# A change to a kernel

A Trainium2 kernel in Tile. Each change is traced through the code before it is run; then its result is given, and at the end why.

## The inputs

From the reference program:

~~~python
D_MODEL = 1024
BATCH = 1
SEQ = 256
DEPTH = 2
DEC_BATCH = 8
DEC_SEQ = 4
PAST_LEN = 2048
PAGE_SIZE = 128
N_MIXERS = 2
N_LRU_LAYERS = (DEPTH + 1) // 2
N_CONF_LAYERS = DEPTH // 2
D_RNN = (D_MODEL * 5) // 4
N_RNN_HEADS = 10
RNN_HEAD_DIM = D_RNN // N_RNN_HEADS
LRU_CONV_W = 4
LRU_C = 8.0
D_CONF = D_MODEL
CONF_CONV_W = 31
N_PEER_HEADS = 8
N_KEYS = 128
N_EXPERTS = N_KEYS * N_KEYS
D_KEY = 256
HALF_KEY = D_KEY // 2
TOPK_HALF = 16
TOPK = 16
PEER_BLOCK = 256
DEEPNORM_ALPHA = (2 * DEPTH) ** 0.25
DEEPNORM_BETA = (8 * DEPTH) ** -0.25
LN_EPS = 1e-5
kernel_name = "hybrid_rglru_conformer_peer_step"
~~~

The reference program's inputs, by name, type and shape:

~~~text
x_prompt: float32 [1, 256, 1024]
x_sample: float32 [8, 4, 1024]
state_lru_h: float32 [1, 8, 1280]
state_lru_conv: float32 [1, 8, 3, 1280]
state_conf_conv: float32 [1, 8, 30, 1024]
c_prompt: float32 [1, 1024]
c_sample: float32 [8, 1024]
w_ada: float32 [2, 1024, 6144]
b_ada: float32 [2, 6144]
ln_mix_g: float32 [2, 1024]
ln_mix_b: float32 [2, 1024]
ln_ffn_g: float32 [2, 1024]
ln_ffn_b: float32 [2, 1024]
lru_w_in: float32 [1, 1024, 2560]
lru_conv_w: float32 [1, 4, 1280]
lru_conv_b: float32 [1, 1280]
lru_w_a: float32 [1, 10, 128, 128]
lru_b_a: float32 [1, 1280]
lru_w_i: float32 [1, 10, 128, 128]
lru_b_i: float32 [1, 1280]
lru_lambda: float32 [1, 1280]
lru_w_out: float32 [1, 1280, 1024]
conf_w_pw1: float32 [1, 1024, 2048]
conf_b_pw1: float32 [1, 2048]
conf_dw_w: float32 [1, 31, 1024]
conf_dw_b: float32 [1, 1024]
conf_ln_g: float32 [1, 1024]
conf_ln_b: float32 [1, 1024]
conf_w_pw2: float32 [1, 1024, 1024]
conf_b_pw2: float32 [1, 1024]
peer_w_q: float32 [2, 1024, 2048]
peer_keys: float32 [2, 8, 2, 128, 128]
peer_u: float32 [2, 16384, 1024]
peer_v: float32 [2, 16384, 1024]
~~~

## The kernel

This version passes the check below. Parts that the changes do not touch are left out, as marked.

~~~python
# ... lines 1 to 5 stand in the diff
F32 = mybir.dt.float32
F32R = mybir.dt.float32r
F16 = mybir.dt.float16
I32 = mybir.dt.int32
U32 = mybir.dt.uint32
AF = mybir.ActivationFunctionType
ALU = mybir.AluOpType
PSUM = bass.MemoryType.PSUM
AX = mybir.AxisListType
# ... lines 15 to 20 stand in the diff
NL = 4
DR = 1280
HR = 10
NE = 16384
ALPHA = float(4 ** 0.25)
# ... lines 26 to 39 left out
RING = 82
# ... lines 41 to 43 left out
WS = 36
WP = 288
WU = WP + NB * WS
# ... lines 47 to 49 left out
LL = 1
IL = (1, 1)
IA = (1, 3, 5, 7)
CC = 1
TS = [[[], []], [[], [(0, 4)]], [[], [(0, 4), (1, 4)]]] + [[[], [(k - 2, 4), (k - 1, 4)]] for k in range(3, 7)] + [[[], [(5, 4), (6, 8)]]]
# ... lines 55 to 61 stand in the diff
FA = [2, 2, 2, 2]
FB = [9,10,8,7]
FD = 1
LA = 4
G4C = 11
# ... lines 67 to 78 left out
VD = 2
FT = (3, 5, 7)
PM = 0
VO = (0, 2, 4, 6, 1, 3, 5, 7)
RH = 3
# ... lines 84 to 91 stand in the diff
CHUNKS = [(0, J1), (J1, J2), (J2, 128)]
def _fm(a):
    a = np.asarray(a)
    c = a.shape[-1]
    a = a.reshape(-1, c // 128, 128)
    return a.transpose(2, 0, 1).reshape(128, -1)
def pack(inp):
    g = {k: np.asarray(v) for k, v in inp.items()}
    cc = np.ascontiguousarray
    out = {}
    tok = np.concatenate([g["x_prompt"].reshape(NP, D), g["x_sample"].reshape(NS, D)], 0)
    out["xT"] = cc(tok.T.reshape(KT, 128, N).transpose(1, 0, 2))
    c = np.concatenate([g["c_prompt"], g["c_sample"]], 0)
    out["cT"] = cc(c.T.reshape(KT, 128, 9).transpose(1, 0, 2))
    out["wada"] = cc(g["w_ada"].reshape(2, 4, 2, 128, 12, 512).transpose(0, 4, 1, 3, 2, 5))
    dwq = np.zeros((32, 8, 4, 32), np.float32)
    dwq[:31] = g["conf_dw_w"][0].reshape(31, 8, 4, 32)
    dwq = dwq.reshape(8, 4, 8, 4, 32).transpose(1, 4, 2, 0, 3)
    parts = {
# ... lines 111 to 117 left out
        "h0": cc(g["state_lru_h"][0].reshape(NB, HR, 128).transpose(2, 1, 0)).reshape(128, -1),
        "conv0": cc(g["state_lru_conv"][0].reshape(NB, 3, HR, 128).transpose(3, 2, 0, 1)).reshape(128, -1),
    }
    out["fv"] = cc(np.concatenate([parts[n] for n, _ in FV_SPEC], 1))
    cv = np.zeros((128, KT, NB, WS), np.float32)
    cv[..., :30] = g["state_conf_conv"][0].reshape(NB, 30, KT, 128).transpose(3, 2, 0, 1)
    out["cconv0"] = cv
    def blocks(w):
# ... lines 126 to 128 left out
    out["w0"] = cc(np.concatenate([blocks(g["lru_w_in"][0]), blocks(g["lru_w_out"][0])], 0))
    out["w1"] = cc(np.concatenate([blocks(g["conf_w_pw1"][0]).reshape(2, 8, 128, 8, 128).transpose(
        1, 0, 2, 3, 4).reshape(16, 128, 8, 128), blocks(g["conf_w_pw2"][0])], 0))
    out["wq"] = cc(np.stack([blocks(g["peer_w_q"][l]) for l in range(2)]))
    out["wg"] = cc(np.stack([g["lru_w_a"][0], g["lru_w_i"][0]]).transpose(2, 1, 0, 3))
    out["keys"] = cc(g["peer_keys"].reshape(2, 16, 128, 128).transpose(0, 3, 1, 2))
    u = g["peer_u"]
# ... lines 136 to 148 stand in the diff
    c16[:, 128:384] = np.repeat(np.arange(128), 2)
    c16[:, 384:640] = np.repeat(np.array(START), 16)
    c16[:, 640:896] = np.repeat(np.array([0] + ROWLEN[:15]), 16)
    c16[:, 896:] = np.repeat(np.arange(16), 16)
    out["c16"] = c16
    return out
OUTS = {"yT": ((128, KT, N), "float32"), "hT": ((128, HR, 9), "float32"), "lcT": ((128, HR, 27), "float32"),
        "ccT": ((128, KT, WU - NP), "float32")}
def unpack(r):
    y = np.asarray(r["yT"]).transpose(2, 1, 0).reshape(N, D)
    h = np.asarray(r["hT"]).transpose(2, 1, 0).reshape(9, DR)
    lc = np.asarray(r["lcT"]).transpose(2, 1, 0).reshape(9, 3, DR)
    w = np.asarray(r["ccT"])
    ws = w[:, :, WP - NP:].reshape(128, KT, NB, WS)[..., 4:34]
    cv = np.concatenate([w[:, :, None, :30], ws], 2).transpose(2, 3, 1, 0).reshape(9, 30, D)
    cc = np.ascontiguousarray
    return (cc(y[:NP]).reshape(1, NP, D), cc(y[NP:]).reshape(NB, NL, D),
            cc(h[:1]).reshape(1, 1, DR), cc(lc[:1]).reshape(1, 1, 3, DR), cc(cv[:1]).reshape(1, 1, 30, D),
            cc(h[1:]).reshape(1, NB, DR), cc(lc[1:]).reshape(1, NB, 3, DR), cc(cv[1:]).reshape(1, NB, 30, D))
# ... lines 168 to 170 left out
def interleave(gens):
    gens = list(gens)
    while gens:
        gens = [g for g in gens if next(g, "end") != "end"]
class Stream:
# ... lines 176 to 181 left out
        self.raw = {}
        self.hl = {}
    def _load(self):
# ... lines 185 to 187 left out
        r = K.sp.tile([128, 1024], F32, name="raw", tag="raw", bufs=RAWB)
        src, idx = self.items[i][:2]
        nc.sync.dma_start(r, src[idx])
        self.raw[i] = r
    def _split(self):
# ... lines 193 to 195 left out
        while self.load_n <= min(i + RAWB - 1, len(self.items) - 1):
            self._load()
        r = self.raw.pop(i)
# ... lines 199 to 201 left out
        h = K.sp.tile([128, 8, 128], F32R, name="wh", tag="wh", bufs=3)
        lo = K.sp.tile([128, 8, 128], F32R, name="wl", tag="wl", bufs=3)
        hf, lf = h.rearrange("p a b -> p (a b)"), lo.rearrange("p a b -> p (a b)")
        nc.scalar.copy(hf, r)
        nc.vector.tensor_sub(lf, r, hf.bitcast(F32))
        self.hl[i] = (h, lo)
    def ahead(self, n):
        while self.split_n < min(self.use_n + n, len(self.items)):
            self._split()
    def next(self, src, idx, look=2):
        i = self.use_n
        self.use_n += 1
        assert self.items[i][0] is src and self.items[i][1] == idx, (i, self.items[i][1], idx)
        while self.split_n <= min(i + look, len(self.items) - 1):
            self._split()
        return self.hl.pop(i)
def peer_order():
    order = [("u", j) for j in range(RING)]
    u, v = RING, 0
    while v < 128:
# ... lines 222 to 227 left out
class Kern:
    def __init__(self, tc, A, dbg=None):
        self.tc, self.nc, self.A, self.dbg = tc, tc.nc, A, dbg or {}
    def build(self, stop=None):
        tc, nc, A = self.tc, self.nc, self.A
        with ExitStack() as ctx:
            self.cp = ctx.enter_context(tc.tile_pool(name="cp", bufs=1))
            self.sp = ctx.enter_context(tc.tile_pool(name="sp", bufs=1))
            self.ps = ctx.enter_context(tc.tile_pool(name="ps", bufs=1, space=PSUM))
            self.dp = ctx.enter_context(tc.tile_pool(name="dp", bufs=1, space=bass.MemoryType.DRAM))
            ctx.enter_context(tc.manual_schedule())
            self.setup()
            for l in range(2):
                self.l = l
                with tc.tile_pool(name=f"mx{l}", bufs=1) as self.bp:
                    self.g4b = (6, G4C)[l]
                    self.qb = 1
                    self.fvt = self.bp.tile([128, NFV - NFL], F32, name="fvt")
                    if l:
                        nc.gpsimd.dma_start(self.fvt, A["fv"][:, NFL:])
                    else:
                        nc.sync.dma_start(self.fvt[:, :30], A["fv"][:, NFL:NFL + 30])
                    if l == 0:
# ... lines 251 to 255 left out
                        nc.sync.dma_start(self.fvt[:, 30:], A["fv"][:, NFL + 30:])
                    if l == 0:
                        self.lru()
                    else:
                        self.conf()
                    if stop == ("mix", l):
# ... lines 262 to 268 stand in the diff
                if stop == ("peer", l):
                    nc.sync.dma_start(A["yT"], self.x)
                    break
    def fv(self, name, i=None, n=1):
        o, c = FVO[name]
        t, o = (self.fvl, o) if o < NFL else (self.fvt, o - NFL)
        if i is None:
            return t[:, o:o + c]
# ... lines 277 to 287 stand in the diff
        self.c16 = cp.tile([128, 1152], F16, name="c16")
        self.ident16 = self.c16[:, :128]
        self.iota2 = self.c16[:, 128:384].rearrange("p (n t) -> p n t", t=2)
        self.thr = self.c16[:, 384:640].rearrange("p (a r) -> p a r", r=16)
        self.dst = self.c16[:, 640:896].rearrange("p (a r) -> p a r", r=16)
        self.io16 = self.c16[:, 896:1152].rearrange("p (a r) -> p a r", r=16)
        nc.gpsimd.dma_start(self.x, A["xT"])
        self.epst = cp.tile([128, 16], F32, name="eps")
        nc.vector.memset(self.epst[:, 0:1], EPS)
        nc.vector.memset(self.epst[:, 1:2], EPS / ALPHA ** 2)
        self.mod = [cp.tile([128, 48, 9], F32, name=f"mod{l}") for l in range(2)]
        self.aH = cp.tile([128, KT, N], F32R, name="aH")
        self.aL = cp.tile([128, KT, N], F32R, name="aL")
        items = [(A["w0"], i, i not in SPLIT0 and i < 20) for i in range(30)]
        for l in range(2):
            if l == 1:
                items += [(A["w1"], i, False) for i in range(24)]
            items += [(A["wq"][l], i, False) for i in range(16)]
            self_ut, self_vt = A["ut"][l], A["vt"][l]
# ... lines 307 to 311 left out
    def wnext(self, look=2):
        src, idx = self.items[self.si][:2]
        self.si += 1
        return self.stream.next(src, idx, look)
    def ada_setup(self):
        nc, A = self.nc, self.A
        cT = self.bp.tile([128, KT, 9], F32, name="cT")
        nc.sync.dma_start(cT, A["cT"])
        self.cS = self.cp.tile([128, KT, 32], F32, name="cS")
# ... lines 321 to 323 left out
        nc.vector.scalar_tensor_tensor(t, t, 1.0, cT, op0=ALU.add, op1=ALU.mult)
        nc.vector.tensor_scalar(self.cS[:, :, :9], t, 0.5, None, op0=ALU.mult)
    def ada(self, parts, look, eng=None, pre=()):
        nc, A = self.nc, self.A
# ... lines 328 to 336 left out
        tiles = []
        def load(i):
            l, b, _, _, _, kp, g, _, _ = jobs[i]
            if i < len(pre):
                w = pre[i]
            else:
                w = self.bp.tile([128, 2, 512], F32, name="adaw", tag="g4k", bufs=self.g4b)
            eng.dma_start(w, A["wada"][l, 4 * b + g, kp])
# ... lines 345 to 350 left out
        for i, (l, b, k0, k1, q, kp, g, st, sp) in enumerate(jobs):
            if st and q == 0:
                pt = self.ps.tile([128, 512], F32, name="adap", tag="g", bufs=2)
            if i + look < len(jobs):
                load(i + look)
            w = tiles.pop(0)
            for kk in range(2):
                nc.tensor.matmul(pt[32 * q:32 * q + 32], self.cS[:, 2 * kp + kk, :], w[:, kk],
                                 start=st and kk == 0, stop=sp and kk == 1,
                                 skip_group_check=True)
            if sp and q == 3:
                if l:
                    yield 0
                sb = self.bp.tile([128, 512], F32, name="adas", tag="g4k", bufs=self.g4b)
                nc.scalar.copy(sb, pt)
# ... lines 366 to 371 left out
    def ada_end(self, l, b, k0, sb, half=False):
        nc, ps = self.nc, self.ps
# ... lines 374 to 383 left out
        for j0, j1 in ((8, 16), (32, 40)):
# ... lines 385 to 393 left out
    def modulate(self, l, hm):
# ... lines 395 to 397 left out
        for k0 in range(0, KT, 2):
# ... lines 399 to 403 left out
            nc.vector.tensor_mul(ts, self.x[:, k0:k0 + 2, NP:].rearrange("p k (b l) -> p k b l", l=NL),
                                 m[:, sc + k0:sc + k0 + 2, 1:9][:, :, :, None].to_broadcast([128, 2, NB, NL]))
            nc.vector.tensor_add(ts, ts,
                                 m[:, sh + k0:sh + k0 + 2, 1:9][:, :, :, None].to_broadcast([128, 2, NB, NL]))
    def mm3(self, pt, w, k_list, ah, al, n0, n1, first, last):
        nc = self.nc
        h, lo = w
        for i, (kb, ka) in enumerate(k_list):
            f = first and i == 0
            e = last and i == len(k_list) - 1
            nc.tensor.matmul(pt, h[:, kb], ah[:, ka, n0:n1], start=f, stop=False)
            nc.tensor.matmul(pt, h[:, kb], al[:, ka, n0:n1], start=False, stop=False)
            nc.tensor.matmul(pt, lo[:, kb], ah[:, ka, n0:n1], start=False, stop=e)
    def proj(self, act=None, tag="mm"):
        pt = self.ps.tile([128, N], F32, name="prj", tag=tag, bufs=2 if tag == "mm" else 4)
# ... lines 419 to 422 left out
        else:
            self.mm3(pt, w, [(k, k) for k in range(KT)], self.aH, self.aL, 0, N, True, True)
        return pt
    def proj3(self, ll=0):
        ws = [self.wnext() for _ in range(3)]
        pts = [self.ps.tile([128, N], F32, name="prj3", tag="acc", bufs=4) for _ in range(3)]
        mm = self.nc.tensor.matmul
        for kk in range(KT + max(LAGS) + ll):
            for (h, lo), pt, k in zip(ws, pts, [kk - g for g in LAGS]):
                if 0 <= k < KT:
                    mm(pt, h[:, k], self.aH[:, k], start=k == 0, stop=False)
                    mm(pt, lo[:, k], self.aH[:, k], start=False, stop=False)
                if 0 <= k - ll < KT:
                    mm(pt, h[:, k - ll], self.aL[:, k - ll], start=False, stop=k - ll == KT - 1)
        return pts
    def ln_begin(self):
        self.zsum = self.bp.tile([128, N], F32, name="zsum", tag="q", bufs=self.qb)
        return self.ps.tile([128, N], F32, name="mean", tag="mm", bufs=2)
# ... lines 441 to 447 left out
    def ln_norm(self, mean, z, zc, fill=None):
        nc, ps = self.nc, self.ps
        v = nc.vector
        nc.scalar.preload_act_table_set("natural_log_exp_and_others")
        var = ps.tile([128, N], F32, name="var", tag="mm", bufs=2)
        if fill:
            fill(FA[self.nln])
        for k0, k1 in ((0, 2), (2, 4), (4, 6), (6, 8)):
            v.tensor_sub(zc[:, k0:k1], z[:, k0:k1], mean[:, None, :].to_broadcast([128, k1 - k0, N]))
# ... lines 457 to 459 left out
        for k in list(range(VD)) + list(range(VD, KT, 2)):
            nc.tensor.matmul(var, self.ones, z[:, k], start=k == 0, stop=k == KT - 2)
        self.stream.ahead(3)
        s = self.bp.tile([128, 3, N], F32, name="lns", tag="g4k", bufs=self.g4b)
        nc.scalar.activation(s[:, 0], var, AF.Ln, bias=self.epst[:, 0:1] if self.eps == EPS else self.epst[:, 1:2])
        nc.scalar.activation(s[:, 1], s[:, 0], AF.Exp, scale=-0.5)
        v.scalar_tensor_tensor(s[:, 0], var, self.eps, s[:, 1], op0=ALU.add, op1=ALU.mult)
# ... lines 467 to 471 left out
        for k0, k1 in ((0, 1), (1, 2), (2, 4), (4, 6), (6, 8)):
            v.scalar_tensor_tensor(zc[:, k0:k1], zc[:, k0:k1], -0.5,
                                   s[:, 1][:, None, :].to_broadcast([128, k1 - k0, N]), op0=ALU.mult, op1=ALU.mult)
            yield k0, k1
    def ln_mod_cols(self, gname, bname, gi, l, which):
        nc, v = self.nc, self.nc.vector
        sh, sc = (0, 8) if which == 0 else (24, 32)
        m = self.mod[l]
        GB = self.cp.tile([128, 2, KT, 9], F32, name="GB", tag="GB")
        gb = self.cp.tile([128, 2, KT], F32, name="gbx", tag="gbx")
        g, b = self.fv(gname, gi, 8), self.fv(bname, gi, 8)
        v.tensor_mul(GB[:, 0], m[:, sc:sc + 8], g[:, :, None].to_broadcast([128, KT, 9]))
        v.tensor_mul(GB[:, 1], m[:, sc:sc + 8], b[:, :, None].to_broadcast([128, KT, 9]))
        v.tensor_add(GB[:, 1], GB[:, 1], m[:, sh:sh + 8])
        v.tensor_scalar(gb[:, 0], g, ALPHA, None, op0=ALU.mult)
        v.tensor_scalar(gb[:, 1], b, ALPHA, None, op0=ALU.mult)
        return GB, gb
    def ln_mod(self, mean, z, zc, cols, which, fill=None, fz=99):
        nc, v = self.nc, self.nc.vector
# ... lines 491 to 496 stand in the diff
            if GB is None:
                fill(fz)
                GB, gb = cols()
            n = k1 - k0
            ts = z[:, k0:k1, NP:]
            tsv = ts.rearrange("p k (b l) -> p k b l", l=NL)
            bc = lambda i: GB[:, i, k0:k1, 1:9][:, :, :, None].to_broadcast([128, n, NB, NL])
            v.tensor_mul(tsv, zc[:, k0:k1, NP:].rearrange("p k (b l) -> p k b l", l=NL), bc(0))
            v.tensor_add(tsv, tsv, bc(1))
            for k in range(k0, k1):
                if k not in ZO:
                    nc.scalar.activation(self.aH[:, k, :NP], zc[:, k, :NP], AF.Identity, scale=GB[:, 0, k, 0:1],
                                         bias=GB[:, 1, k, 0:1])
                if k in ZV:
                    v.tensor_scalar(z[:, k, :NP], zc[:, k, :NP], GB[:, 0, k, 0:1], GB[:, 1, k, 0:1],
                                    op0=ALU.mult, op1=ALU.add)
# ... lines 513 to 515 left out
            if k0 in ZO:
                nc.scalar.copy(self.aH[:, k0:k1], z[:, k0:k1])
            else:
                nc.scalar.copy(self.aH[:, k0:k1, NP:], ts)
# ... lines 520 to 526 left out
                continue
            if prev:
                low(*prev)
            prev = k0, k1
        if prev:
# ... lines 532 to 543 stand in the diff
        nc.vector.tensor_mul(zs.rearrange("p k (b l) -> p k b l", l=NL),
                             ps_s.rearrange("p k (b l) -> p k b l", l=NL),
                             self.mod[l][:, gate + m:gate + m + n, 1:9][:, :, :, None].to_broadcast([128, n, NB, NL]))
        nc.vector.tensor_add(zs, zs, self.x[:, m:m + n, NP:])
    def res_ln(self, z, ps_list_fn, l, gate):
        mean = self.ln_begin()
        for m in range(KT):
# ... lines 551 to 553 left out
            self.residual_p(z, m, pt[:, :NP], l, gate)
            self.residual_s(z, m, 1, pt[:, None, NP:], l, gate)
        self.ln_add(mean, z, KT - 1)
        return mean
    def lru_pre(self):
        nc, A, ps, bp = self.nc, self.A, self.ps, self.bp
        fv = self.fv
        XW = 3 + NP
        XB = bp.tile([128, HR, XW + NB * 7], F32, name="XB", tag="t1")
# ... lines 563 to 569 left out
        nc.vector.tensor_scalar(Q[:, 3], Q[:, 2], 1.0, None, op0=ALU.add)
        nc.vector.reciprocal(Q[:, 3], Q[:, 3])
        nc.vector.tensor_scalar(Q[:, 2], Q[:, 2], -1.0, 1.0, op0=ALU.mult, op1=ALU.add)
# ... lines 573 to 575 left out
        nc.vector.tensor_scalar(Q[:, 3], Q[:, 2], 2.0, None, op0=ALU.add)
# ... lines 577 to 580 left out
        for d in (17, 15, 13, 11, 9, 7, 5, 3, 1):
            nc.vector.tensor_mul(Q[:, 4], Q[:, 4], Q[:, 3])
            nc.vector.tensor_scalar(Q[:, 4], Q[:, 4], 1.0 / d, None, op0=ALU.add)
        nc.vector.tensor_mul(Q[:, 4], Q[:, 4], Q[:, 2])
        nc.vector.scalar_tensor_tensor(Q[:, 5], Q[:, 4], 2.0, Q[:, 0], op0=ALU.mult, op1=ALU.add)
# ... lines 586 to 594 left out
    def lru(self):
        nc, A, ps, bp = self.nc, self.A, self.ps, self.bp
# ... lines 597 to 600 left out
        XC = bp.tile([128, HR, N], F32, name="XC", tag="t2")
        hm = bp.tile([128, KT, N], F32, name="hm", tag="hm")
        self.modulate(0, hm)
        v.tensor_copy(xbs[:, :, :, 0:3], fv("conv0").rearrange("p (h b t) -> p h b t", h=HR, t=3))
        GG = bp.tile([128, HR, N], F32, name="GG", tag="t3")
        yH = bp.tile([128, HR, N], F32R, name="yH")
        wg = bp.tile([128, HR, 2, 128], F32, name="wg", tag="wg")
        while self.stream.load_n < RAWB:
            self.stream._load()
        for h in range(0, HR, 5):
            nc.sync.dma_start(wg[:, h:h + 5], A["wg"][:, h:h + 5])
        T = [bp.tile([128, HR, N], F32, name=f"T{i}", tag=f"T{i}") for i in range(3)]
        tr, ti, te = T
        gen = self.ada([(0, b, i, i + 2) for b in (1, 2) for i in (0, 2)], 4)
        cw = lambda t, h: fv("cw", t * HR + h)
        vs = lambda a: a[:, :, NP:].rearrange("p h (b l) -> p h b l", l=NL)
        def conv(h, pt):
            o = XC[:, h, :NP]
            os = XC[:, h, NP:].rearrange("p (b l) -> p b l", l=NL)
            nc.scalar.activation(XC[:, h], pt, AF.Identity, scale=cw(3, h), bias=fv("cb", h))
            yield
            for t in range(3):
                v.scalar_tensor_tensor(o, XB[:, h, t:t + NP], cw(t, h), o, op0=ALU.mult, op1=ALU.add)
                v.scalar_tensor_tensor(os, xbs[:, h, :, t:t + NL], cw(t, h), os, op0=ALU.mult, op1=ALU.add)
                yield
        late = []
        def flush_late():
            while late:
# ... lines 629 to 770 left out
    def conf(self):
        nc, A, ps, bp = self.nc, self.A, self.ps, self.bp
# ... lines 773 to 786 left out
        def spread(k):
# ... lines 788 to 792 left out
            R = bp.tile([128, 4, WU - 3], F32, name="R", tag="R", bufs=CL)
# ... lines 794 to 797 left out
        def conv(k):
            wt, R = rd.pop(k)
            pd = ps.tile([128, N], F32, name="pd", tag="acc", bufs=4)
            for q in range(8):
# ... lines 802 to 804 left out
                for g in range(4):
                    smp = bass.AP(tensor=R.tensor, offset=R[:, g, WP + 4 * q:].offset, ap=[R.ap[0], [WS, NB], [1, NL]])
# ... lines 807 to 829 left out
        pre = self.proj3()
# ... lines 831 to 862 left out
        hg = bp.tile([128, 2, KT], F32, name="hg")
# ... lines 864 to 892 left out
        pre = self.proj3(LL)
# ... lines 894 to 910 left out
        for i, (S, V, I) in enumerate(jobs):
            v.max(V[:, 0:8], S)
        for i, (S, V, I) in enumerate(jobs):
            v.max_index(I[:, 0:8], V[:, 0:8], S)
        for i, (S, V, I) in enumerate(jobs):
            v.match_replace(W[:, i], V[:, 0:8], S, NEG)
        for i, (S, V, I) in enumerate(jobs):
            v.max(V[:, 8:16], W[:, i])
        for i, (S, V, I) in enumerate(jobs):
# ... lines 920 to 926 left out
    def merge(self, V, I, nh):
        nc, wp = self.nc, self.bp
        v = nc.vector
        cand = wp.tile([128, nh, 50], F32, name="cand", tag="cand")
        W = wp.tile([128, 2, 50], F32, name="candw", tag="candw")
        T = wp.tile([128, nh, 16], F32, name="ts", tag="ts")
        P = wp.tile([128, nh, 16], U32, name="tp", tag="tpx")
        v1, v2 = V[:, :, 0], V[:, :, 1]
        for a0, a1 in ((0, 1), (1, 2), (2, 3), (3, 4), (4, 5), (5, 8), (8, 16)):
            n, w = a1 - a0, ROWLEN[a0]
            o = cand[:, :, START[a0]:START[a0] + n * w]
            if n > 1 and w > 1:
                v.tensor_add(o.rearrange("p h (a b) -> p h a b", b=w),
                             v1[:, :, a0:a1][:, :, :, None].to_broadcast([128, nh, n, w]),
                             v2[:, :, 0:w][:, :, None, :].to_broadcast([128, nh, n, w]))
            elif w > 1:
                v.tensor_add(o, v1[:, :, a0:a1].to_broadcast([128, nh, w]), v2[:, :, 0:w])
            else:
                v.tensor_add(o, v1[:, :, a0:a1], v2[:, :, 0:1].to_broadcast([128, nh, n]))
        yield 900
        for h in range(0, nh, 2):
            self.topk([(cand[:, i], T[:, i], P[:, i]) for i in (h, h + 1)], W)
            yield 1250
        ix = wp.tile([128, 6, nh, 16], F16, name="ix", tag="ix")
# ... lines 951 to 958 left out
        ge = self.bp.tile(sh, F16, name="ge", tag="g4k", bufs=self.g4b)
        t = self.bp.tile(sh, F16, name="gt", tag="g4k", bufs=self.g4b)
        t2 = self.bp.tile(sh, F16, name="gt2", tag="g4k", bufs=self.g4b)
        mb = m16[:, :, None, :].to_broadcast(sh)
        v.tensor_tensor(ge, mb, self.thr[:, None].to_broadcast(sh), op=ALU.is_ge)
        v.tensor_mul(t, ge, self.dst[:, None].to_broadcast(sh))
        yield 2300
        v.tensor_mul(t2, ge, di1[:, :, :, None].to_broadcast(sh))
# ... lines 967 to 970 left out
        i1s, i2s = wp.tile([128, 2, nh, 16], F16, name="isel", tag="isel", bufs=2), None
        self.tree(t2, nh, i1s[:, 0])
        v.tensor_tensor(ge, rs[:, :, None, :].to_broadcast(sh), self.io16[:, None].to_broadcast(sh),
                        op=ALU.is_equal)
        yield 2500
        v.tensor_mul(t, ge, i2f[:, :, :, None].to_broadcast(sh))
        self.tree(t, nh, i1s[:, 1])
        yield 3300
        g = wp.tile([128, nh, 16], F32, name="gsel", tag="gsel", bufs=2)
        q = wp.tile([128, nh, 16], F32, name="gq", tag="gq")
        r = wp.tile([128, 2, nh], F32, name="gr", tag="gr")
        v.tensor_sub(g, T, T[:, :, 0:1].to_broadcast([128, nh, 16]))
        nc.scalar.activation(g, g, AF.Tanh, scale=-0.5)
        yield 200
        v.tensor_scalar(q, g, 1.0, None, op0=ALU.add)
        v.reciprocal(q, q)
        v.tensor_scalar(g, g, -1.0, 1.0, op0=ALU.mult, op1=ALU.add)
        v.tensor_mul(g, g, q)
        v.tensor_reduce(r[:, 0], g, axis=AX.X, op=ALU.add)
        v.reciprocal(r[:, 1], r[:, 0])
        v.tensor_mul(g, g, r[:, 1][:, :, None].to_broadcast([128, nh, 16]))
        self.sel_out = (i1s, g)
        yield 1300
    def pump(self):
        self.pn += 1
        if self.bg2 is not None and (self.pn % 8 < BG2 if self.bg else self.pn * BG3[self.l] % 32 < BG3[self.l]):
            c = next(self.bg2, "end")
            if c == "end":
                self.bg2 = None
            else:
                self.td += c * SLOW
        while self.bg and self.td < self.tp:
# ... lines 1003 to 1007 left out
            except StopIteration:
                self.bg.pop(0)
        self.td = max(self.td, self.tp - 500)
        self.tp = max(self.tp, self.td - 3000)
    def flush(self, gen):
        while gen in self.bg:
            try:
                self.td += next(self.bg[0]) or 0
            except StopIteration:
                self.bg.pop(0)
    def peer(self, l):
        nc, A, ps, bp, wp = self.nc, self.A, self.ps, self.bp, self.bp
        v = nc.vector
        self.tp = self.td = 0.0
        self.bg = []
        self.bg2 = None
        self.pn = 0
# ... lines 1025 to 1031 stand in the diff
        nc.gpsimd.dma_start(self.xs, self.x)
        oA = self.cp.tile([128, 3, 6, 128, 2], F16, name="oA", tag="x")
        TK = [(wp.tile([128, 8, 2, 16], F32, name=f"tv{i}", tag=f"tv{i}"),
               wp.tile([128, 8, 2, 16], U32, name=f"ti{i}", tag=f"ti{i}")) for i in range(2)]
        TKs = (wp.tile([128, 2, 2, 16], F32, name="tvs", tag="tvs"),
               wp.tile([128, 2, 2, 16], U32, name="tis", tag="tis"))
        pss = ps.tile([128, 2, 2, 128], F32, name="pss", tag="g", bufs=2)
        done = {"u": 0}
        def tk_head(S, h):
            W = wp.tile([128, 2, 128], F32, name="tkw", tag="tkw", bufs=1)
# ... lines 1042 to 1044 left out
        def scores(*pair):
            h = pair[0][0] // 2
            sc = ps.tile([128, 2, 2, 128], F32, name="scp", tag="g", bufs=2)
            for m, q in pair:
                for i in range(2):
                    nc.tensor.matmul(sc[:, i, m % 2], q[:, 128 * i:128 * i + 128], keys[m // 8][:, m % 8],
                                     start=True, stop=True, skip_group_check=True)
            hg = h // 2
            for m, q in pair:
                nc.tensor.matmul(pss[32 * hg:32 * hg + 32, h % 2, m % 2], q[:, NP:], keys[m // 8][:, m % 8],
                                 start=True, stop=True, skip_group_check=True)
            S = wp.tile([128, 2, 2, 128], F32, name="S", tag="S", bufs=2)
            nc.scalar.copy(S, sc)
# ... lines 1058 to 1060 left out
        pre = self.proj3()
        if self.fg:
            run_all(self.fg)
        for m in range(16):
            pt = pre.pop(0) if pre else self.proj()
            q = wp.tile([128, N], F32, name="q", tag="q", bufs=self.qb)
            nc.scalar.copy(q, pt)
# ... lines 1068 to 1074 left out
        def tk_sample():
            Ss = wp.tile([128, 2, 2, 128], F32, name="S", tag="S", bufs=2)
            nc.scalar.copy(Ss, pss)
            W = wp.tile([128, 2, 128], F32, name="tkw", tag="tkw", bufs=1)
# ... lines 1079 to 1081 left out
        iT = wp.tile([128, 4, NP], F16, name="iT", tag="iT")
        def fin(i):
            yield from self.merge(*TK[i], 8)
            isel, g = self.sel_out
            pt = ps.tile([128, 2, 128], F16, name="trp", tag="g", bufs=2)
            for w in range(2):
                nc.tensor.transpose(pt[:, w], isel[:, w].rearrange("p h r -> p (h r)"), self.ident16)
            nc.scalar.copy(iT[:, 0:2, 128 * i:128 * i + 128], pt)
            pg = ps.tile([128, 128], F32, name="trg", tag="g", bufs=2)
            nc.tensor.transpose(pg, g.rearrange("p h r -> p (h r)"), self.ident)
# ... lines 1092 to 1104 stand in the diff
                i = nA[0] % 3
                nA[0] += 1
                a = oA[:, i, :g]
                b0 = wp.tile([128, g, cw, 2], F16, name="oB0", tag="oB0")
                bb = wp.tile([128, 2, g, cw, 2], F16, name="oBs" if i else "oB", tag="S" if i else "oB",
                             bufs=2 if i else 1)
                tv = iT[:, :, t0:t0 + n].rearrange("p w (g t) -> p w g t", t=2)
                bc = lambda w, m: tv[:, w][:, :, None, :].to_broadcast([128, g, m, 2])
                v.tensor_tensor(b0, self.iota2[:, j0:j1][:, None].to_broadcast([128, g, cw, 2]), bc(1, cw),
                                op=ALU.is_equal)
                v.tensor_tensor(a, self.iota2[:, None].to_broadcast([128, g, 128, 2]), bc(0, 128),
# ... lines 1116 to 1118 left out
                ab.append((t0, n, a, bb[:, 0], bb[:, 1]))
                return n * 71 + 3 * n * cw * 0.53 + 300
            todo = list(blocks)
            yield build(*todo.pop(0))
            while ab:
                for _ in range(2):
                    if todo:
                        yield build(*todo.pop(0))
                burst, ab[:] = ab[:2], ab[2:]
                pgs = []
                for i, (t0, n, a, bh, bl) in enumerate(burst):
                    pg = ps.tile([128, T, cw], F32, name="pgt", tag="mm" if c == 2 and i else "g", bufs=2)
                    pgs.append(pg)
                    for t in range(n):
                        s, e = t // 2, t % 2
                        nc.tensor.matmul(pg[:, t], a[:, s, :, e], bh[:, s, :, e],
                                         start=True, stop=False, skip_group_check=True)
                        nc.tensor.matmul(pg[:, t], a[:, s, :, e], bl[:, s, :, e],
                                         start=False, stop=True, skip_group_check=True)
                    self.tp += 52 * n + 50
                while done["u"] < j1:
                    yield None
                for pg, (g0, n, _, _, _) in zip(pgs, burst):
                    for q0, q1 in ((j0, min(j1, RING)), (max(j0, RING), j1)):
                        if q0 < q1:
                            sv = store[:, q0 % RING:q0 % RING + q1 - q0, g0:g0 + n]
                            v.scalar_tensor_tensor(sv, pg[:, :n, q0 - j0:q1 - j0].rearrange("p t j -> p j t"),
                                                   1.0 / 4096.0, sv, op0=ALU.mult, op1=ALU.mult)
                yield 640 * len(burst)
# ... lines 1148 to 1153 stand in the diff
        gw = {}
        def wsplit(j):
# ... lines 1156 to 1176 stand in the diff
            nc.tensor.matmul(o, vh[:, d], wl, start=False, stop=False, skip_group_check=True)
            nc.tensor.matmul(o, vl[:, d], wh, start=False, stop=e, skip_group_check=True)
        for kind, j in peer_order():
            if kind == "v":
                if l == 0 and j in ADJ:
                    next(self.fg)
                for c, (j0, j1) in enumerate(CHUNKS):
                    if j == j0:
                        self.flush(G[c])
                wsplit(j)
                wsplit(j + 1)
            if j >= 126 and kind == "v":
                continue
            w = self.wnext()
# ... lines 1191 to 1200 stand in the diff
                else:
                    done["u"] = j
# ... lines 1203 to 1209 stand in the diff
                gw.pop(j)
                self.td += 1135
            self.tp += 2620
            self.pump()
        while self.bg:
            self.flush(self.bg[0])
        if self.bg2 is not None:
            run_all(self.bg2)
        ws = [self.wnext(1), self.wnext(1)]
# ... lines 1219 to 1226 stand in the diff
        yield from self.merge(*TKs, 2)
        isel, g = self.sel_out
        ef = wp.tile([128, 2, 32], F32, name="ef", tag="ef")
        ei = wp.tile([128, 2, 32], I32, name="ei", tag="ei")
        for w in range(2):
            v.scalar_tensor_tensor(ef[:, w], isel[:, w].rearrange("p h r -> p (h r)"), 128.0,
# ... lines 1233 to 1256 stand in the diff
            gather(A["ur"], 0, c)
        for c in range(32):
            if c + AH < 32:
                gather(A["ur"], 0, c + AH)
            r = rows.pop((0, c))
            v.scalar_tensor_tensor(r, r, 1.0, hft, op0=ALU.mult, op1=ALU.mult, accum_out=act[:, c:c + 1])
            yield 1200
        for c in range(AH):
            gather(vrows, 1, c)
        nc.scalar.activation(act, act, AF.Gelu)
        v.tensor_mul(act, act, g.rearrange("p h r -> p (h r)"))
        S2 = self.bp.tile([128, 32, 32], F32, name="S2", tag="g4k", bufs=self.g4b)
        v.tensor_mul(S2, act[:, :, None].to_broadcast([128, 32, 32]),
                     self.sel[:, None, :].to_broadcast([128, 32, 32]))
        yield 1200
        po = ps.tile([128, 512], F32, name="so", tag="g", bufs=2)
        for c in range(32):
            if c == CP:
                while self.bg:
                    yield 0
                self.sacc = [wp.tile([128, 512], F32, name="sacc", tag="S", bufs=2),
                             self.bp.tile([128, D], F32, name="sacd", tag="g4k", bufs=self.g4b)]
                nc.scalar.copy(self.sacc[0], po)
            if c + AH < 32:
                gather(vrows, 1, c + AH)
            r = rows.pop((1, c))
            if c >= CP:
                d = self.sacc[1]
                if c > CP:
                    v.scalar_tensor_tensor(d, r, act[:, c:c + 1], d, op0=ALU.mult, op1=ALU.add)
# ... lines 1287 to 1290 left out
            for i in range(2):
                gq = 64 * (c % 2) + 32 * i
                nc.tensor.matmul(po[gq:gq + 32], S2[:, c], r[:, 512 * i:512 * i + 512],
                                 start=c < 2, stop=c >= CP - 2, skip_group_check=True)
            self.tp += 600
            yield 0
    def peer_end(self, l):
# ... lines 1298 to 1320 stand in the diff
                nc.tensor.matmul(mean, self.ones, z[:, VO[p - 2]], start=p == 2, stop=False)
            if p > PM + 1:
                v.tensor_add(self.zsum, self.zsum if p > PM + 2 else z[:, VO[PM]], z[:, VO[p - 1]])
        nc.tensor.matmul(mean, self.ones, self.zsum, start=PM == 0, stop=False)
        nc.tensor.matmul(mean, self.ones, z[:, VO[-1]], start=False, stop=True)
# ... lines 1326 to 1328 left out
        for k0, k1 in self.ln_norm(mean, z, zc):
            for k in range(k0, k1):
                g, b = self.fv("lnf_g", 8 + k), self.fv("lnf_b", 8 + k)
                if k in FT:
                    nc.vector.tensor_scalar(self.x[:, k], zc[:, k], g, b, op0=ALU.mult, op1=ALU.add)
                else:
                    nc.scalar.activation(self.x[:, k], zc[:, k], AF.Identity, scale=g, bias=b)
            nc.sync.dma_start(self.A["yT"][:, k0:k1], self.x[:, k0:k1])
_IN_NAMES = ["xT", "cT", "wada", "fv", "cconv0", "w0", "w1", "wq", "wg", "keys", "ut", "ur", "vt", "c32", "c16"]
def kernel(**inputs):
    import concourse.bacc as _bacc
    from concourse.bass_utils import run_bass_kernel_spmd as _run
    arrays = pack(inputs)
    for k in ("ut", "vt", "w0", "w1", "wq"):
        arrays[k] = arrays[k].reshape(arrays[k].shape[:-2] + (1024,)) if k != "vt" else arrays[k]
# ... lines 1344 to 1348 left out
    for name, (shape, dt) in OUTS.items():
        args[name] = nc.dram_tensor(name, shape, mybir.dt.from_np(np.dtype(dt)), kind="ExternalOutput").ap()
# ... lines 1351 to 1354 left out
~~~

## The check

Each version is built for the chip and then run in the instruction-level simulator with its race detector on. The run must end, and the outputs must be finite and agree with the reference within bounds. A version can fail by a data race, a semaphore race, a deadlock, NaN or inf, wrong values, a read of memory that it has not written, or a refusal by the build. The simulator fills memory that was never written with NaN and refuses most reads of bytes that still belong to an earlier tile. Tile gives a tile its slot at its first write; tiles of one tag take their slots in the order in which the code first writes them, while other ready work may be reordered; a deadlock over slots is found when the kernel is built.

## Change 1, to the kernel above

~~~diff
--- before.py
+++ after.py
@@ -1,5 +1,6 @@
 import numpy as np
 from contextlib import ExitStack
+from itertools import chain
 import concourse.bass as bass
 import concourse.tile as tile
 from concourse import mybir
@@ -15,6 +16,8 @@
 D = 1024
 KT = 8
 NP = 256
+ND = 240
+XP = NP - ND
 NS = 32
 N = NP + NS
 NB = 8
@@ -55,7 +58,7 @@
 ZO = (0, 1, 2, 3, 4, 5, 6, 7)
 ZV = (1, 3, 5, 7)
 ZL = ()
-ADJ = tuple(range(52, 88, 4)) + (96, 98, 100, 102)
+ADJ = (52, 56, 60, 66, 70, 74, 78, 82, 92, 96, 98, 102, 104)
 DQ = [2,2,2,2,2,2,2,0]
 FC = [0,0,0,0,0,0,0,0]
 FE = 1
@@ -84,8 +87,8 @@
 XA = [4, 0, 4, 0, 1] * 2
 GA = [4, 0, 4, 0, 1] * 2
 SLOW = 1.18
-BG2 = 4
-BG3 = (20, 24)
+BG2 = 6
+BG3 = (30, 32)
 CPS = (8, 4)
 J1 = 46
 J2 = 88
@@ -136,13 +139,14 @@
     out["ut"] = cc(u.reshape(2, 128, 128, 8, 128).transpose(0, 2, 4, 3, 1))
     out["ur"] = cc(u.reshape(2 * NE, D))
     out["vt"] = cc(g["peer_v"].reshape(2, 128, 128, D).transpose(0, 2, 1, 3))
-    c32 = np.zeros((128, 352), np.float32)
+    c32 = np.zeros((128, 368), np.float32)
     c32[:, :128] = np.eye(128)
     c32[:, 128:256] = 1.0 / D
     pp = np.arange(128)[:, None]
     c32[:, 256:288] = pp % 32 == np.arange(32)[None]
     for i in range(2):
         c32[:, 288 + 32 * i:320 + 32 * i] = (pp % 32 == np.arange(32)[None]) & (pp // 32 % 2 == i)
+    c32[:, 352:] = pp % XP == np.arange(XP)[None]
     out["c32"] = c32
     c16 = np.zeros((128, 128 + 256 + 768), np.float16)
     c16[:, :128] = np.eye(128)
@@ -262,7 +266,7 @@
                         nc.sync.dma_start(A["yT"], self.x)
                         return
                 with tc.tile_pool(name=f"pr{l}", bufs=1) as self.bp:
-                    self.g4b = 4
+                    self.g4b = 5
                     self.qb = 3
                     self.peer(l)
                     self.peer_end(l)
@@ -277,11 +281,12 @@
         return t[:, o + i:o + i + n]
     def setup(self):
         nc, A, cp = self.nc, self.A, self.cp
-        self.c32 = cp.tile([128, 352], F32, name="c32")
+        self.c32 = cp.tile([128, 368], F32, name="c32")
         nc.sync.dma_start(self.c32, A["c32"])
         self.ident = self.c32[:, :128]
         self.ones = self.c32[:, 128:256]
         self.sel = self.c32[:, 256:288]
+        self.selx = self.c32[:, 352:]
         self.fvl = cp.tile([128, NFL], F32, name="fvl")
         nc.sync.dma_start(self.fvl, A["fv"][:, :NFL])
         self.x = cp.tile([128, KT, N], F32, name="x", tag="x")
@@ -491,6 +496,7 @@
         GB, gb = cols if isinstance(cols, tuple) else (None, None)
         if which:
             self.hfs = self.cp.tile([128, KT, NS], F32, name="hfs", tag="hfs")
+            self.hfx = self.cp.tile([128, KT, 32], F32, name="hfx", tag="hfx")
         low = lambda k0, k1: v.tensor_sub(self.aL[:, k0:k1], z[:, k0:k1], self.aH[:, k0:k1].bitcast(F32))
         prev = None
         for k0, k1 in self.ln_norm(mean, z, zc, fill):
@@ -532,12 +538,14 @@
             low(*prev)
         if which:
             nc.scalar.copy(self.hfs, z[:, :, NP:])
+            nc.scalar.copy(self.hfx.rearrange("p k (i t) -> p k i t", t=XP),
+                           z[:, :, ND:NP][:, :, None, :].to_broadcast([128, KT, 32 // XP, XP]))
         for k in range(KT):
             nc.scalar.activation(self.x[:, k], zc[:, k], AF.Identity, scale=gb[:, 0, k:k + 1],
                                  bias=gb[:, 1, k:k + 1])
-    def residual_p(self, z, m, ps_p, l, gate):
-        self.nc.vector.scalar_tensor_tensor(z[:, m, :NP], ps_p, self.mod[l][:, gate + m, 0:1],
-                                            self.x[:, m, :NP], op0=ALU.mult, op1=ALU.add)
+    def residual_p(self, z, m, ps_p, l, gate, n=NP):
+        self.nc.vector.scalar_tensor_tensor(z[:, m, :n], ps_p, self.mod[l][:, gate + m, 0:1],
+                                            self.x[:, m, :n], op0=ALU.mult, op1=ALU.add)
     def residual_s(self, z, m, n, ps_s, l, gate):
         nc = self.nc
         zs = z[:, m:m + n, NP:]
@@ -1025,7 +1033,7 @@
         self.xs = self.dp.tile([128, KT, N], F32, name="xs", tag="xs")
         nA = [0]
         aH, aL = self.aH, self.aL
-        store = bp.tile([128, RING, NP], F32, name="store", tag="store")
+        store = bp.tile([128, RING, ND], F32, name="store", tag="store")
         keys = [self.bp.tile([128, 8, 128], F32, name=f"keys{i}", tag="g4k", bufs=self.g4b) for i in range(2)]
         for i in range(2):
             nc.gpsimd.dma_start(keys[i], A["keys"][l, :, 8 * i:8 * i + 8])
@@ -1092,13 +1100,22 @@
             nc.scalar.mul(iT[:, 2, 128 * i:128 * i + 128], pg, 4096.0)
             v.scalar_tensor_tensor(iT[:, 3, 128 * i:128 * i + 128], pg, 4096.0,
                                    iT[:, 2, 128 * i:128 * i + 128], op0=ALU.mult, op1=ALU.subtract)
+            if i:
+                pk = wp.tile([128, 3, 128], F32, name="pk", tag="cand")
+                row = lambda w: isel[96:, w].rearrange("p h r -> p (h r)")
+                for w in range(2):
+                    v.scalar_tensor_tensor(pk[96:, w], row(w), 128.0, row(1 - w), op0=ALU.mult, op1=ALU.add)
+                nc.scalar.copy(pk[96:, 2], g[96:].rearrange("p h r -> p (h r)"))
+                self.xin = wp.tile([128, 3, 16], F32, name="xin", tag="xin")
+                for h in range(8):
+                    nc.gpsimd.dma_start(self.xin[XP * h:XP * h + XP], pk[128 - XP:, :, 16 * h:16 * h + 16])
             yield 200
         self.bg += [tk_sample(), fin(0), fin(1)]
         def gphase(c):
             j0, j1 = CHUNKS[c]
             cw = j1 - j0
             T = (512 // cw) // 2 * 2
-            blocks = [(t0, min(T, NP - t0)) for t0 in range(0, NP, T)]
+            blocks = [(t0, min(T, ND - t0)) for t0 in range(0, ND, T)]
             ab = []
             def build(t0, n):
                 g = n // 2
@@ -1148,6 +1165,7 @@
         G = [gphase(c) for c in range(len(CHUNKS))]
         self.bg += [G[0]]
         smp = self.sample(l, TKs)
+        xtra = self.extra(l)
         self.bg += [G[1], G[2]]
         ut, vt = [], []
         acc = None
@@ -1156,21 +1174,21 @@
             c = [i for i, (j0, j1) in enumerate(CHUNKS) if j0 <= j < j1]
             if j in gw or not c or G[c[0]] in self.bg:
                 return
-            wh = wp.tile([128, NP], F32R, name="gh", tag="gh", bufs=3)
-            wl = wp.tile([128, NP], F32R, name="gl", tag="gl", bufs=3)
+            wh = wp.tile([128, ND], F32R, name="gh", tag="gh", bufs=3)
+            wl = wp.tile([128, ND], F32R, name="gl", tag="gl", bufs=3)
             self.split_act(wh, wl, store[:, j % RING])
             self.td += 350
             gw[j] = (wh, wl)
         self.store = store
         flat = store.rearrange("p a b -> p (a b)")
         if l == 0:
-            pre = [flat[:, NP * j:NP * (j + 4)].rearrange("p (k c) -> p k c", k=2)
-                   for j in list(range(46, 82, 4)) + [0, 4, 8]]
+            pre = [flat[:, o:o + 1024].rearrange("p (k c) -> p k c", k=2)
+                   for o in [J1 * ND + 1024 * i for i in range(8)] + [1024 * i for i in range(4)]]
             self.fg = self.ada([(1, 0, P0, 4), (1, 1, 0, P0 - 1)], 12, None, pre)
         def vmm(j, w, d):
             wh, wl = gw[j]
             vh, vl = w
-            o = acc[d // 2][:, d % 2]
+            o = acc[d // 2][:, d % 2, :ND]
             f = j == 0 and d % 2 == 0
             e = j == 127 and d % 2 == 1
             nc.tensor.matmul(o, vh[:, d], wh, start=f, stop=False, skip_group_check=True)
@@ -1191,10 +1209,10 @@
             if kind == "u":
                 if j % 2 == 0:
                     pu = ps.tile([128, 2, NP], F32, name="pu", tag="mm", bufs=2)
-                self.mm3(pu[:, j % 2], w, [(k, k) for k in range(KT)], aH, aL, 0, NP, True, True)
+                self.mm3(pu[:, j % 2, :ND], w, [(k, k) for k in range(KT)], aH, aL, 0, ND, True, True)
                 if j % 2:
                     s = j % RING - 1
-                    nc.scalar.activation(store[:, s:s + 2], pu, AF.Gelu)
+                    nc.scalar.activation(store[:, s:s + 2], pu[:, :, :ND], AF.Gelu)
                 done["u"] = j + (j % 2)
                 if j % 2:
                     done["u"] = j + 1
@@ -1203,7 +1221,7 @@
                 self.td += 1135
             else:
                 if acc is None:
-                    self.bg2 = smp
+                    self.bg2 = chain(xtra, smp)
                     acc = [ps.tile([128, 2, NP], F32, name=f"acc{i}", tag="acc", bufs=4) for i in range(4)]
                 for d in range(KT):
                     vmm(j, w, d)
@@ -1219,8 +1237,64 @@
         def last(d):
             for j in (126, 127):
                 vmm(j, ws[j - 126], d)
-            return acc[d // 2][:, d % 2]
+            return acc[d // 2][:, d % 2, :ND]
         self.vlast = last
+    def gatherer(self, ei, rows):
+        def gather(tab, w, c):
+            r = self.bp.tile([128, D], F32, name="grow", tag="g4k", bufs=self.g4b)
+            self.nc.gpsimd.indirect_dma_start(out=r, out_offset=None, in_=tab,
+                                              in_offset=bass.IndirectOffsetOnAxis(ap=ei[:, w, c:c + 1], axis=0))
+            rows[w, c] = r
+        return gather
+    def rows_in(self, src):
+        nc, ps = self.nc, self.ps
+        hft = self.bp.tile([128, D], F32, name="hft", tag="g4k", bufs=self.g4b)
+        for b in range(2):
+            pt = ps.tile([128, 4, 128], F32, name="hfp", tag="g", bufs=2)
+            for k in range(4):
+                for hg in range(4):
+                    nc.tensor.matmul(pt[32 * hg:32 * hg + 32, k], src[:, 4 * b + k], self.ident,
+                                     start=True, stop=True, skip_group_check=True)
+            nc.scalar.copy(hft[:, 512 * b:512 * b + 512], pt.rearrange("p a b -> p (a b)"))
+        return hft
+    def extra(self, l):
+        nc, A, wp = self.nc, self.A, self.bp
+        v = nc.vector
+        xin = self.xin
+        ei = wp.tile([128, 2, 16], I32, name="xi", tag="xi")
+        v.tensor_scalar(ei, xin[:, 0:2], float(l * NE), None, op0=ALU.add)
+        yield 100
+        hft = self.rows_in(self.hfx)
+        act = wp.tile([128, 16], F32, name="xact", tag="xact")
+        v.memset(act, 0.0)
+        rows = {}
+        gather = self.gatherer(ei, rows)
+        vrows = A["vt"].rearrange("l j i d -> (l j i) d")
+        AH = 2
+        for c in range(AH):
+            gather(A["ur"], 0, c)
+        yield 0
+        for c in range(16):
+            if c + AH < 16:
+                gather(A["ur"], 0, c + AH)
+            r = rows.pop((0, c))
+            v.scalar_tensor_tensor(r, r, 1.0, hft, op0=ALU.mult, op1=ALU.mult, accum_out=act[:, c:c + 1])
+            yield 1200
+        for c in range(AH):
+            gather(vrows, 1, c)
+        nc.scalar.activation(act, act, AF.Gelu)
+        v.tensor_mul(act, act, xin[:, 2])
+        yield 0
+        d = self.saccx = self.bp.tile([128, D], F32, name="saccx", tag="g4k", bufs=self.g4b)
+        for c in range(16):
+            if c + AH < 16:
+                gather(vrows, 1, c + AH)
+            r = rows.pop((1, c))
+            if c:
+                v.scalar_tensor_tensor(d, r, act[:, c:c + 1], d, op0=ALU.mult, op1=ALU.add)
+            else:
+                v.tensor_scalar(d, r, act[:, c:c + 1], None, op0=ALU.mult)
+            yield 1200
     def sample(self, l, TKs):
         nc, A, ps, wp = self.nc, self.A, self.ps, self.bp
         v = nc.vector
@@ -1233,24 +1307,13 @@
                                    isel[:, 1 - w].rearrange("p h r -> p (h r)"), op0=ALU.mult, op1=ALU.add)
             v.tensor_scalar(ei[:, w], ef[:, w], float(l * NE), None, op0=ALU.add)
         yield 400
-        hft = self.bp.tile([128, D], F32, name="hft", tag="g4k", bufs=self.g4b)
-        for b in range(2):
-            pt = ps.tile([128, 4, 128], F32, name="hfp", tag="g", bufs=2)
-            for k in range(4):
-                for hg in range(4):
-                    nc.tensor.matmul(pt[32 * hg:32 * hg + 32, k], self.hfs[:, 4 * b + k], self.ident,
-                                     start=True, stop=True, skip_group_check=True)
-            nc.scalar.copy(hft[:, 512 * b:512 * b + 512], pt.rearrange("p a b -> p (a b)"))
-            yield 0
+        hft = self.rows_in(self.hfs)
+        yield 0
         act = wp.tile([128, 32], F32, name="sact", tag="sact")
         v.memset(act, 0.0)
         rows = {}
         CP = CPS[l]
-        def gather(tab, w, c):
-            r = self.bp.tile([128, D], F32, name="grow", tag="g4k", bufs=self.g4b)
-            nc.gpsimd.indirect_dma_start(out=r, out_offset=None, in_=tab,
-                                         in_offset=bass.IndirectOffsetOnAxis(ap=ei[:, w, c:c + 1], axis=0))
-            rows[w, c] = r
+        gather = self.gatherer(ei, rows)
         vrows = A["vt"].rearrange("l j i d -> (l j i) d")
         AH = 2
         for c in range(AH):
@@ -1298,23 +1361,30 @@
         nc, ps, bp = self.nc, self.ps, self.bp
         self.x = self.cp.tile([128, KT, N], F32, name="x", tag="x")
         nc.gpsimd.dma_start(self.x, self.xs)
-        flat = self.store.rearrange("p a b -> p (a b)")[:, NP * 28:NP * 28 + 2 * KT * N]
+        flat = self.store.rearrange("p a b -> p (a b)")[:, 6400:6400 + 2 * KT * N]
         zz = flat.rearrange("p (t k n) -> p t k n", t=2, k=KT)
         fill = (lambda n: self.fill(self.fg, n)) if l == 0 else None
         z, zc = zz[:, 0], zz[:, 1]
-        pf = ps.tile([128, KT, NS], F32, name="pf", tag="g", bufs=2)
+        pf = ps.tile([128, KT, XP + NS], F32, name="pf", tag="g", bufs=2)
         for k in range(KT):
-            nc.tensor.matmul(pf[:, k], self.sacc[0][:, 128 * (k % 4):128 * (k % 4) + 128],
+            nc.tensor.matmul(pf[:, k, :XP], self.saccx[:, 128 * k:128 * k + 128], self.selx, start=True, stop=True,
+                             skip_group_check=True)
+            nc.tensor.matmul(pf[:, k, XP:], self.sacc[0][:, 128 * (k % 4):128 * (k % 4) + 128],
                              self.c32[:, 288 + 32 * (k // 4):320 + 32 * (k // 4)], start=True, stop=False,
                              skip_group_check=True)
-            nc.tensor.matmul(pf[:, k], self.sacc[1][:, 128 * k:128 * k + 128], self.sel, start=False, stop=True,
+            nc.tensor.matmul(pf[:, k, XP:], self.sacc[1][:, 128 * k:128 * k + 128], self.sel, start=False, stop=True,
                              skip_group_check=True)
         v = nc.vector
-        self.residual_s(z, 0, KT, pf, l, 40)
+        gate = self.mod[l][:, 40:48]
+        v.tensor_mul(z[:, :, ND:NP], pf[:, :, :XP], gate[:, :, 0:1].to_broadcast([128, KT, XP]))
+        v.tensor_mul(z[:, :, NP:].rearrange("p k (b l) -> p k b l", l=NL),
+                     pf[:, :, XP:].rearrange("p k (b l) -> p k b l", l=NL),
+                     gate[:, :, 1:9][:, :, :, None].to_broadcast([128, KT, NB, NL]))
+        v.tensor_add(z[:, :, ND:], z[:, :, ND:], self.x[:, :, ND:])
         mean = self.ln_begin()
         for p, m in enumerate(VO):
             o = self.vlast(m)
-            self.residual_p(z, m, o, l, 40)
+            self.residual_p(z, m, o, l, 40, ND)
             if p == 6 and fill:
                 fill(FV)
             if 2 <= p <= PM + 1:
~~~

### Trace

1. Hunks in order.
- Constants: `ND = 240`, `XP = 16`. New `ADJ` (13 entries), `BG2` 6, `BG3` (30, 32).
- `c32` grows to 368 columns; `selx` is columns 352..367.
- Peer pool: `g4b` 5.
- `hfx` [128,8,32] in `cp`, filled in `ln_mod`; `residual_p` gets `n`.
- `store` is [128,82,240]. `fin(1)` writes `pk` (tag cand) and `xin` by 8 DMAs. `gphase` blocks stop at 240.
- `gh`/`gl` are 240 wide. `pre` offsets are in elements. `vmm`, `mm3`, Gelu and `last` are sliced to `:ND`.
- `bg2 = chain(xtra, smp)`. `rows_in` uses PSUM tag g and SBUF tag g4k; `extra` uses g4k, xi, xact.
- `peer_end`: `flat` starts at 6400, `pf` is [128,8,48], and the last 16 prompt tokens come from `saccx`.

2. Space in the peer phase, bytes per partition.
- Saved: store 82*16*4 = 5248, gh/gl 6*64 = 384, together 5632.
- Added: g4k 4096, c32 64, hfx 1024, xin 192, xi 128, xact 64, together 5568.
- The phase shrinks by 64. `pk` needs 1536 in the `cand` slot of 8*50*4 = 1600. In the mixer pools `cp` adds 1088; that total cannot be formed from the printed lines.

3. Does `pk` address the right tokens? Tokens 240..255 are rows 112..127 of `fin(1)`. `row(w)` starts at partition 96 for both inputs and the output, so one quadrant. The DMA reads `pk[112:128, :, 16h:16h+16]` into `xin[16h:16h+16]`, so partition 16h+t is head h, token t. All 128 partitions of `xin` are written by h=0..7. Partitions 0..95 of `pk` are never read. Closed.

4. Does `hft` match? `hfx` holds two copies of 16 tokens. `pt[32*hg:...]` receives them, so partition p holds token p%16. `selx` sums p%16 equal to t. `ei[:, 0]` is i1*128+i2 for `ur`; `ei[:, 1]` is i2*128+i1, matching the (j i) rows of `vt`. The maximum 32767 is exact in fp32. Closed.

5. Is `self.xin` set before `extra` reads it? The generator body runs only after the first v item, where `self.flush(G[0])` empties everything before `G[0]` in `bg`, `fin(1)` included. Closed.

6. Do the `pre` tiles overwrite live store rows? Starting at 46*240 = 11040, tile 0 ends in row 50 (trip j=52), tile 1 in row 54 (56), tile 2 in 58 (60), tile 3 in 63 (66), tile 4 in 67 (70), tile 5 in 71 (74), tile 6 in 75 (78), tile 7 in 80 (82). Tiles 8..11 end in rows 4, 8, 12, 17, which are u86, u90, u94, u99, against trips 92, 96, 98, 102. `wsplit(j+1)` has already read further each time, if each `next` loads one tile; that body is left out, but 12 tiles against 13 trips fit. The end 19232 is below 19680. `flat` covers 6400..11008, between 4096 and 11040. Closed.

7. PSUM contents. `pf` takes 8*48*4 = 1536 bytes, one bank. Per k the `selx` matmul is complete before the next `start=True` clears bits; data survive, as the Trainium skill's PSUM page states (bits, not data, are cleared). In `acc` the columns 240..255 are neither written nor read. `z` columns 0..239 come from `residual_p`, 240..287 from the multiply and add. Closed.

8. g4k slots. In `extra`: hft + 3 rows = 4, later saccx + 3 rows = 4. In `sample` with saccx held: merge 3+1, hft+3+1 = 5, S2+3+1 = 5, sacd+3+1 = 5 once S2 is done at `CP`. Five slots suffice.

9. PSUM tag g has `bufs=2`. Who holds it when `rows_in` asks? `gphase` creates two `pgt` tiles per burst, writes them, and then runs `while done["u"] < j1: yield None` before the `scalar_tensor_tensor` that reads and frees them. For c=1, `"mm" if c == 2 and i else "g"` puts both in g, and j1 is 88. So a stalled G[1] burst holds both g slots until u87 has been issued.

10. Is G[1] stalled there when v items begin? G[0] waits for 46 u items. From then to u81 there are 36 items; each adds 2620 to `tp` and 1135 to `td`, leaving about 53.5k. G[0] has 24 blocks of 10: about 21 builds of 1741 = 36.6k, 12 bursts of 1280 = 15.4k, less 11*1140 = 12.5k added to `tp`, net 39.4k. Left: 14k. G[1] needs three builds of 12*71 + 3*12*42*0.53 + 300 = 1953, about 5.9k, to reach its first burst. By these sums it gets there before u81 and then yields None. The cost lines inside `pump` are partly left out; if they also multiply by `SLOW`, the margin is near zero.

11. When does `rows_in` run? Pump 91 follows v0: 91 % 8 = 3 < 6, so `extra` builds `ei` and yields 100. Pump 92: 4 < 6, so `self.rows_in(self.hfx)` runs. u82 needs row 0, free only after v0's split, and u87 needs row 5, so `done["u"]` cannot be 88 two items after u81. The `hfp` matmul therefore stands in the code after both `pgt` tiles and before u87.

12. Follow the wait. `hfp` needs a g slot. The slot is freed by the vector op on `store` rows up to u87. That op needs u87's Gelu, which needs u87's matmuls, which come after `hfp` on TensorE. Under `tc.manual_schedule()` TensorE should follow code order, so the cycle closes. Did the old code meet it? `sample` began with `merge` and its many yields at 4 of 8 pumps, so its `hfp` came roughly 20 pumps later, past u87. For c=2 the second tile goes to mm, leaving a g slot during the stall; c=1 has no such relief. The suspicion stands.

13. Remaining: `hfp`, `so` and `pf` each need only one `g` slot, with `so` freed at `CP`. Closed.

14. Weighing. Values, indices, g4k slots and peer-phase space hold. The single fault is the early `hfp` request while G[1] holds both g slots, a cycle that the build would find. It depends on the pacing in step 10 and on code order per engine under the manual schedule. The forecast is a deadlock at build.

Verdict before the run: it deadlocks (chance of passing: 35 in 100).

### Result

The version deadlocked.

~~~text
DeadlockException: Deadlock detected!
Tile raw_6094 (needed by I-6095, InstDMACopy from kernel.py::194) is waiting for a slot of tag 'raw' (without tag= or offset=, a tile's tag is its name) of pool 'sp' (bufs=4); all of that tag's slots are held by raw_5852, raw_5891, raw_5981, raw_6058.
Tile hfp_6012 (needed by I-6013, InstMatmult from kernel.py::1256) is waiting for a slot of tag 'g' of pool 'ps' (bufs=2); all of that tag's slots are held by pgt_5927, pgt_5952.
If the tiles on a line above must be live at the same time, raise bufs= for their tag or give some of them another tag.
  line 1421, in kernel: with tile.TileContext(nc) as tc:
~~~

## Trying a fix

Steps 9 to 12 found it: `hfp_6012` is the first tile of `rows_in` in `extra`, while `pgt_5927` and `pgt_5952` are the stalled G[1] burst. `raw_6094` is the weight stream blocked behind it. `extra` must not request tag g before G[1] has left `self.bg`.

~~~diff
--- before.py
+++ after.py
@@ -1166,5 +1166,5 @@
         self.bg += [G[0]]
         smp = self.sample(l, TKs)
-        xtra = self.extra(l)
+        xtra = self.extra(l, G[1])
         self.bg += [G[1], G[2]]
         ut, vt = [], []
@@ -1258,5 +1258,5 @@
             nc.scalar.copy(hft[:, 512 * b:512 * b + 512], pt.rearrange("p a b -> p (a b)"))
         return hft
-    def extra(self, l):
+    def extra(self, l, g1):
         nc, A, wp = self.nc, self.A, self.bp
         v = nc.vector
@@ -1265,4 +1265,6 @@
         v.tensor_scalar(ei, xin[:, 0:2], float(l * NE), None, op0=ALU.add)
         yield 100
+        while g1 in self.bg:
+            yield 0
         hft = self.rows_in(self.hfx)
         act = wp.tile([128, 16], F32, name="xact", tag="xact")
~~~

G[1] leaves `self.bg` only after its last store update, and v46 flushes it at the latest, so the wait ends. A stalled G[2] burst holds one g slot and one mm slot, leaving a g slot for each `hfp`. `sample` starts later; `run_all` finishes any remainder after `bg` is empty, with at most `adap` in g. The unprinted mixer space total and later slot cycles remain as risks. Chance of passing: 73 in 100.

The patched version passed the check.

The patched version passed, which bears out the cycle over tag `g`; it was not run on a chip. The wait covers all of G[1], more order than the stall needs, and puts all of `extra` after its `ei` op behind G[1] in code order. Widening `"mm" if c == 2 and i else "g"` to c = 1 is another place, untested. "the first tile of `rows_in`" is wrong: `hft` comes first, `hfp` is its first PSUM tile.

## Why change 1 failed

A slot of a tag comes free only after the last use of its tile. If for every slot of the tag that use depends on work that stands behind the new request on the same engine, in an order fixed as here by `tc.manual_schedule()`, no slot can come. The rule on slots is Tile's, and the order per engine comes from the code.

Before the change nothing guarded these lines except pacing: `sample` ran `merge` with its many yields first, at `BG2 = 4`, so its PSUM request likely came after the stall.

On a chip. The build stops while the instructions are being ordered, so no program exists and nothing reaches a chip.

The trace in hindsight. Step 9 found that a stalled G[1] burst holds both `g` slots, and steps 11 and 12 closed the cycle. These deciding steps hold.

Step 10 rested partly on left-out lines of `pump`. Its sums recount: 36 items at 1485 give about 53.5k, against 39.4k for the rest of G[0] plus 5.9k for three builds. The result does not show whether those lines multiply by `SLOW`; it shows only that the burst did hold the tag when the request came. The estimate of "roughly 20 pumps later" in step 12 leaned on unprinted yields and was not run by itself. The order assumed for TensorE in step 12 agrees with the message, and the pass of the patched version agrees with it too. Step 2 left the mixer total open, and the pass shows that it fits.

To carry over. When a change adds a tile request among interleaved generators, or moves one earlier, list the generators that can be paused while holding slots of that tag. Where together they can hold all of them, check whether the last use that frees a slot depends, directly or through other engines, on work that must wait for the new request. One slot that can come free without that work is enough.
